# A change to a kernel

A Trainium2 kernel in raw Bass. Each change is traced through the code before it is run; then its result is given, and at the end why.

## The inputs

From the reference program:

~~~python
D_MODEL = 2048
BATCH = 1
SEQ = 256
DEPTH = 2
MEM_LEN = 256
DN_HEADS = 8
DN_HEAD_DIM = 128
DN_WIDTH = DN_HEADS * DN_HEAD_DIM
DN_CONV = 4
DN_CHUNK = 64
CV_WIDTH = D_MODEL // 2
CV_KERNEL = 31
SB_HEADS = 16
SB_HEAD_DIM = D_MODEL // SB_HEADS
SB_WIDTH = SB_HEADS * SB_HEAD_DIM
SB_BLOCK = 128
MEM_HEADS = 4
MEM_HEAD_DIM = D_MODEL // 8
MEM_WIDTH = MEM_HEADS * MEM_HEAD_DIM
N_EVEN = (DEPTH + 1) // 2
N_ODD = DEPTH // 2
EVEN_IN = 3 * DN_WIDTH + DN_WIDTH + 2 * DN_HEADS + 2 * CV_WIDTH + CV_WIDTH + 2 * MEM_WIDTH
EVEN_MIX = DN_WIDTH + CV_WIDTH + MEM_WIDTH
ODD_IN = 3 * SB_WIDTH + SB_WIDTH + 2 * MEM_WIDTH
ODD_MIX = SB_WIDTH + MEM_WIDTH
EPS = 1e-6
kernel_name = "hybrid_deltanet_conformer_stickbreak_memory"
_drawn_inputs = setup_inputs
def setup_inputs(seed: int = 0) -> dict:
    key = jax.random.key(seed)
    ks = jax.random.split(key, 24)
    f32 = jnp.float32
    nrm = lambda k, shape, scale: jax.random.normal(k, shape, f32) * scale
    gain = lambda k, shape: 1.0 + 0.05 * jax.random.normal(k, shape, f32)
    dt = jnp.exp(jax.random.uniform(ks[9], (N_EVEN, DN_HEADS), f32,
                                    math.log(1e-3), math.log(1e-1)))
    return {
        "x": nrm(ks[0], (BATCH, SEQ, D_MODEL), 1.0),
        "mem": nrm(ks[1], (BATCH, MEM_LEN, D_MODEL), 1.0),
        "mem_norm_g": gain(ks[2], (D_MODEL,)),
        "w_mem_kv": nrm(ks[3], (D_MODEL, 2 * MEM_WIDTH), D_MODEL ** -0.5),
        "mem_k_norm_g": gain(ks[4], (MEM_HEAD_DIM,)),
        "ev_norm_g": gain(ks[5], (N_EVEN, D_MODEL)),
        "ev_w_in": nrm(ks[6], (N_EVEN, D_MODEL, EVEN_IN), D_MODEL ** -0.5),
        "ev_conv_qkv": nrm(ks[7], (N_EVEN, DN_CONV, 3 * DN_WIDTH), DN_CONV ** -0.5),
        "ev_a_log": jnp.log(jax.random.uniform(ks[8], (N_EVEN, DN_HEADS), f32, 1.0, 16.0)),
        "ev_dt_bias": dt + jnp.log(-jnp.expm1(-dt)),
        "ev_dn_norm_g": gain(ks[10], (N_EVEN, DN_HEAD_DIM)),
        "ev_dw_w": nrm(ks[11], (N_EVEN, CV_KERNEL, CV_WIDTH), CV_KERNEL ** -0.5),
        "ev_dw_b": nrm(ks[12], (N_EVEN, CV_WIDTH), 0.02),
        "ev_ln_g": gain(ks[13], (N_EVEN, CV_WIDTH)),
        "ev_ln_b": nrm(ks[14], (N_EVEN, CV_WIDTH), 0.02),
        "ev_q_norm_m": gain(ks[15], (N_EVEN, MEM_HEAD_DIM)),
        "ev_w_out": nrm(ks[16], (N_EVEN, EVEN_MIX, D_MODEL), EVEN_MIX ** -0.5),
        "od_norm_g": gain(ks[17], (N_ODD, D_MODEL)),
        "od_w_in": nrm(ks[18], (N_ODD, D_MODEL, ODD_IN), D_MODEL ** -0.5),
        "od_q_norm_c": gain(ks[19], (N_ODD, SB_HEAD_DIM)),
        "od_k_norm_c": gain(ks[20], (N_ODD, SB_HEAD_DIM)),
        "od_q_norm_m": gain(ks[21], (N_ODD, MEM_HEAD_DIM)),
        "od_w_out": nrm(ks[22], (N_ODD, ODD_MIX, D_MODEL), ODD_MIX ** -0.5),
    }
def setup_inputs(seed=0):
    import zlib
    import numpy as np
    out = dict(_drawn_inputs(seed))
    spreads = {}
    factors = {'mem_norm_g': 8.0,
     'mem_k_norm_g': 8.0,
     'ev_dn_norm_g': 2.912,
     'ev_dw_b': 6.547,
     'ev_ln_g': 4.456,
     'ev_ln_b': 8.0,
     'ev_q_norm_m': 8.0,
     'od_q_norm_c': 25.932,
     'od_k_norm_c': 24.667,
     'od_q_norm_m': 8.0}
    for name, (base, spread) in spreads.items():
        noise = np.random.default_rng([zlib.crc32(name.encode()), seed]).standard_normal(out[name].shape)
        drawn = base * np.exp(spread * noise) if base else spread * noise
        out[name] = __import__('jax').numpy.asarray(drawn.astype(out[name].dtype))
    for name, factor in factors.items():
        out[name] = (out[name] * factor).astype(out[name].dtype)
    return out
~~~

## The kernel

This version passes the check below. Parts that the changes do not touch are left out, as marked.

~~~python
import math
import concourse.bass as bass
from concourse import mybir
from contextlib import ExitStack
F32 = mybir.dt.float32
F32R = mybir.dt.float32r
BF16 = mybir.dt.bfloat16
ALU = mybir.AluOpType
ACT = mybir.ActivationFunctionType
AX = mybir.AxisListType
D = 2048
S = 256
T = 2
KT = D // 128
DNW, CVW, MW, SBW = 1024, 1024, 1024, 2048
H_DN, H_MEM, H_SB = 8, 4, 16
EPS = 1e-6
NEG = -1.0e30
CONV, TAPS = 4, 31
# ... lines 20 to 25 left out
JOBS = []
# ... lines 27 to 47 left out
F_OA, F_MEM, F_OB, F_OM, F_H, F_ODD = 16, 24, 40, 48, 56, 72
# ... lines 49 to 69 left out
    before = [m for m in range(n) if SLOT[m] == SLOT[n]]
# ... lines 71 to 79 left out
NVEC = _n
# ... lines 81 to 91 left out
def make_plan(last_job):
    placed = []
    def stream(k, pos, items):
        for step, cost in items:
            if step == "at":
                pos = max(pos, cost)
                continue
            if step == "wait":
                pos += cost
                continue
            placed.append((int(pos), k, len(placed), step))
            pos += cost
        return pos
    def after(j):
        return CH0[j + 1] + 3
    def deltanet(g):
# ... lines 108 to 112 left out
        s += [("wait", 1), (("dnB", h0 + 3), 1), (("dnV", g), 2), (("dnR", g), 2.2)]
# ... lines 114 to 123 left out
        return s, last + [("wait", 1)] + [(("d7", h), 2 - 1.2 * g) for h in range(h0, h0 + 4)]
# ... lines 125 to 131 left out
    stream(0, RING + 1, [(("baw", 0), 1), (("ba", 0), 2), (("bat", 0), 4), (("bas", 0), 0)])
# ... lines 133 to 144 left out
    conv = [(("glu", 0), 1)] + [(("gT", ct), 1) for ct in range(4)]
    conv += [(("conv", q), CONV_STEP[0]) for q in range(26)] + [("at", start + 15)]
    conv += [(("conv", q), CONV_STEP[1]) for q in range(26, 32)]
    conv += [("at", after(J_GLU[1] + 1)), (("glu", 1), 1)] + [(("gT", ct), 1) for ct in range(4, 8)]
    conv += [(("conv", q), CONV_STEP[2]) for q in range(32, 64)]
    p = stream(2, after(J_GLU[0] + 1), conv)
# ... lines 151 to 158 stand in the diff
    stream(4, oa + 1, [(("mqs", i), 1) for i in range(2)])
    p = stream(4, after(J_MEM) + 1, [(("mks", 0), 4.5)] + [(("mkT", dt), .5) for dt in range(4)])
    p = stream(4, after(J_MEM + 1), [(("mks", 1), 2.5)] + [(("mkT", dt), .5) for dt in range(4, 8)])
    p = stream(4, p, [(("mqT", dt), .5) for dt in range(8)])
    def attend(n0):
        s = [(("mas", n0), 2)]
        for n in range(n0, n0 + 4):
            s += [(("mat", n), 0)] + ([(("mas", n + 1), 1 if n > n0 else 1.6)] if n < n0 + 3 else [("wait", 1)])
# ... lines 167 to 169 left out
    for k in range(8):
        stream(5, CH0[J_OA] + k // 2 - 2, [(("mf", F_OA + k), 0)])
        stream(5, CH0[J_OB] + k // 2 - 3, [(("mf", F_OB + k), 0)])
        stream(5, CH0[J_OM] + k // 2 - 1, [(("mf", F_OM + k), 0)])
        stream(5, CH0[J_MEM] + k - 2, [(("xt", F_MEM + 2 * k), 0), (("xt", F_MEM + 2 * k + 1), 0)])
# ... lines 175 to 212 left out
def prog(nc, x, mem, vecs, w, a_log, dt_bias, out, last_job=len(JOBS)):
# ... lines 214 to 217 left out
    with ctx:
        def sb(name, shape, dt=F32):
            return ctx.enter_context(nc.sbuf_tensor(name, shape, dt))
        def sem(name):
            return ctx.enter_context(nc.semaphore(name))
# ... lines 223 to 230 left out
        cvr = sb("cvr", [128, 10, S])
        mix = sb("mix", [128, 24, S])
        scr = sb("scr", [128, 1024])
        ident = sb("ident", [128, 128])
        ones = sb("ones", [128, 128])
        negones = sb("negones", [128, 128])
        upto = sb("upto", [128, 128])
        negfrom = sb("negfrom", [128, 128])
        after01 = sb("after01", [128, 128])
        shut = sb("shut", [128, 2, 128], BF16)
# ... lines 241 to 247 stand in the diff
        ba = sb("ba", [128, T, 2 * H_DN])
        alog = sb("alog", [128, H_DN])
        dtb = sb("dtb", [128, H_DN])
# ... lines 251 to 276 left out
        cflat = cvr[:, :, :].rearrange("p a s -> p (a s)")
# ... lines 278 to 297 left out
        vrow = pflat[:, 0:512].rearrange("p (a n) -> p a n", a=4)
# ... lines 299 to 305 left out
        M = [psum(f"mixer{i}") for i in range(4)]
# ... lines 307 to 322 left out
        s_const = sem("constants_made")
# ... lines 324 to 354 left out
        s_rows = sem("dn_rows_copied")
# ... lines 356 to 385 left out
        s_gt = sem("glu_stored")
        s_cv = sem("conv_taps")
        s_mup = sem("ln_sum")
# ... lines 389 to 394 stand in the diff
        s_xn = sem("ln_normalised")
        s_ly = sem("ln_affine")
        s_lt = sem("ln_tanh")
# ... lines 398 to 400 left out
        s_z = sem("gates_stored")
        s_mqs = sem("mq_squares")
# ... lines 403 to 434 left out
        s_dveq = sem("vector_own_steps")
        s_poolq = sem("gpsimd_own_steps")
        def evac_done(j):
            if j in ADDED:
                return s_evD, ADDED.index(j) + 1
# ... lines 440 to 458 stand in the diff
            par = (i // 7) % 2
            return {"first": (s_vt, 1), "vec": (s_vt, 2), "xt": (s_xl, i + 1), "ba": (s_bac, 1), "bat": (s_ba, 1), "bas": (s_gc, 1),
                    "dnT": (s_silu, 2 * i + 2),
                    "dnB": (s_nrm, i + 1), "dnR": (s_rows, i + 1), "dnG": (s_aq, i + 1),
# ... lines 463 to 469 stand in the diff
        last_user, bank_free = {}, {}
        for st, i in [("first", 0)] + plan:
            bank_free[st, i] = [read(*last_user[b]) for b in banks(st, i) if b in last_user]
# ... lines 473 to 532 left out
        mm = nc.tensor.matmul
        act = nc.scalar.activation
        vec = nc.vector
# ... lines 536 to 540 left out
        def _(sp):
            def load_chunk(c):
                j = JOB_OF[c]
                name, r0, c0, _, _ = JOBS[j]
# ... lines 545 to 572 left out
        def _(gp):
            own = [0]
            def link(ins):
                own[0] += 1
                ins.then_inc(s_poolq, 1)
                gp.wait_ge(s_poolq, own[0])
            def keep(t, pattern, base, mult, op, fill):
                link(nc.gpsimd.affine_select(out=t, in_=t, compare_op=op, fill=fill, base=base,
                                             pattern=pattern, channel_multiplier=mult))
            link(nc.gpsimd.memset(ident[:, :], 0.0))
            nc.gpsimd.affine_select(out=ident[:, :], in_=ident[:, :], compare_op=ALU.not_equal, fill=1.0, base=0,
                                    pattern=[[-1, 128]], channel_multiplier=1).then_inc(s_const, 1)
            for t, v in ((identb, 0.0), (ones, 1.0), (negones, -1.0), (upto, 1.0), (negfrom, -1.0), (after01, 1.0),
                         (mhalf, -0.5)):
# ... lines 587 to 592 stand in the diff
            keep(shut[:, 0, :], [[1, 128]], 0, -1, ALU.is_gt, NEG)
            keep(shut[:, 1, :], [[1, 128]], 0, -1, ALU.is_ge, NEG)
            for l in range(7):
                h = 1 << l
                nb = 64 // h
                v = level[:, l, :].rearrange("p (b c r) -> p b c r", b=nb, c=2)[:, :, 1, :]
                link(nc.gpsimd.memset(v, 1.0))
                keep(v, [[-2 * h, nb], [0, h]], 0, 1, ALU.is_ge, 0.0)
                keep(v, [[2 * h, nb], [0, h]], h - 1, -1, ALU.is_ge, 0.0)
            nc.gpsimd.affine_select(out=after01[:, :], in_=after01[:, :], compare_op=ALU.is_gt, fill=0.0, base=0,
                                    pattern=[[1, 128]], channel_multiplier=-1).then_inc(s_const, 1)
            gp.wait_ge(s_const, 2)
# ... lines 605 to 609 left out
            def do_dnB(h):
# ... lines 611 to 614 left out
                nc.gpsimd.tensor_tensor(scr[:, 0:512].rearrange("p (c s) -> p c s", c=2), k, k, ALU.mult).then_inc(s_sq, 1)
# ... lines 616 to 641 left out
            def do_sbn(g):
# ... lines 643 to 645 left out
                for c in range(2):
                    v = pflat[:, 1024 * c:1024 * c + 1024].rearrange("p (a n) -> p a n", n=128)
                    nc.gpsimd.tensor_tensor(v, v, brs[:, g, 8 * c:8 * c + 8].unsqueeze(2).broadcast_to([128, 8, 128]),
                                            ALU.mult).then_inc(s_sbn, 1)
            def do_sbz(h):
                gp.wait_ge(s_sbsp, h + 1)
                v = spz.rearrange("p (a n) -> p a n", a=3)[:, 0:3:2, :]
                nc.gpsimd.tensor_tensor(v, v, after01[:, :].unsqueeze(1).broadcast_to([128, 2, 128]), ALU.mult
                                        ).then_inc(s_sbmk, 1)
            steps = {"rstd": do_rstd, "dnB": do_dnB, "dnG": do_dnG, "d4x": do_d4x, "d6": do_d6, "sbn": do_sbn,
                     "sbz": do_sbz, "mqs": lambda i: mq_power(i, order[i]), "mks": lambda i: mq_power(4 + i, order[4 + i])}
# ... lines 657 to 660 left out
        def _(sc):
            own = [0]
            def link(ins):
                own[0] += 1
                ins.then_inc(s_actq, 1)
                sc.wait_ge(s_actq, own[0])
            def split(c):
                sc.wait_ge(s_raw[c % RAWS], 16 * (c // RAWS + 1))
                if c >= RING:
                    sc.wait_ge(s_pe, c - RING + 1)
                if c == 2 * RING - 1:
                    sc.wait_ge(s_bap, 1)
# ... lines 673 to 681 stand in the diff
            def do_evac(j):
                if j in ADDED:
                    return
                src = 0 if j < J_OA else 1 if j < J_OB else 2
# ... lines 686 to 692 left out
                for t in range(T):
# ... lines 694 to 697 left out
                    ins = act(dst, pj[j % 2][t][:, :], ACT.Copy, scale=rstd[:, src, t:t + 1])
# ... lines 699 to 702 left out
            def do_xt(n):
                sc.wait_ge(s_xp, turned(n))
                fill_wait(n)
                act(xhi[:, SLOT[n], :], M[banks("xt", n)[0]][:, 0:S], ACT.Copy, scale=xt_gain(n)).then_inc(s_xh, 1)
            def do_mf(n):
                sc.wait_ge(*mix_ready(n))
                fill_wait(n)
                act(xhi[:, SLOT[n], :], mix[:, mix_tile(n), :], ACT.Copy).then_inc(s_xh, 1)
# ... lines 711 to 724 left out
            def do_baw(_):
                sc.wait_ge(s_small, 48)
                sc.wait_ge(s_pe, RING)
                act(bah, wba, ACT.Copy).then_inc(s_wbh, 1)
            def do_ba(_):
                sc.wait_ge(s_bap, 1)
                act(bar, M[0][0:16, 0:S], ACT.Copy).then_inc(s_bac, 1)
            def do_bat(_):
# ... lines 733 to 738 left out
                act(beta[:, :, :], ba[:, :, 0:H_DN], ACT.Tanh, scale=0.5).then_inc(s_baA, 1)
# ... lines 740 to 762 left out
            def do_dnB(h):
# ... lines 764 to 767 left out
                act(tok[:, h % 4, :, :], M[2][:, 0:384].rearrange("p (c n) -> p c n", c=3), ACT.Copy).then_inc(s_tok, 1)
# ... lines 769 to 782 left out
            def do_d4x(i):
                pr, l = divmod(i, 7)
                g, par = divmod(pr, 2)
                if l:
                    sc.wait_ge(s_x1p[par], 7 * g + l + 1)
                    act(ofx[:, par, :, :], M[0][:, :].rearrange("p (m n) -> p m n", m=4), ACT.Copy).then_inc(s_x1[par], 1)
            def do_d5a(h):
                sc.wait_ge(s_5ap, h + 1)
                act(dw[h % 2][:, 0, :], M[0][:, 0:128], ACT.Copy).then_inc(s_5a, 1)
            def do_d5b(h):
# ... lines 793 to 795 left out
                act(dw[h % 2][:, 1, :], M[1][:, 0:128], ACT.Copy)
                act(tok[:, h % 4, 0, :], M[1][:, 128:256], ACT.Copy).then_inc(s_5b, 1)
            def do_d5c(h):
# ... lines 799 to 802 left out
                act(dw[h % 2][:, 3, :], M[2][:, 128:256], ACT.Copy, scale=ex[:, g, 2, 2 * hl + 1:2 * hl + 2]).then_inc(s_5cA, 1)
            def do_d5d(h):
                sc.wait_ge(s_5dp, h + 1)
                act(dw[h % 2][:, 2, :], M[0][:, 0:128], ACT.Copy).then_inc(s_5d, 1)
            def do_d5e(h):
                g, hl = h // 4, h % 4
                sc.wait_ge(s_5e, h + 1)
                for t in range(T):
                    ins = act(dw[h % 2][:, 1 + t, :], tok[:, hl, t, :], ACT.Square, accum_out=oss[:, g, 2 * hl + t:2 * hl + t + 1])
                ins.then_inc(s_oss, 1)
            def do_d7(h):
                sc.wait_ge(s_owp, h + 1)
                act(mix[:, h, :], M[2][:, 0:S], ACT.Copy, scale=gain("ev_dn_norm_g", 0)).then_inc(s_mixa, 1)
# ... lines 816 to 818 left out
                act(b, b, ACT.Tanh, scale=0.5).then_inc(s_glt, 1)
            def do_gT(ct):
                sc.wait_ge(s_gtp, ct + 1)
# ... lines 822 to 834 stand in the diff
            def do_lno(ct):
                sc.wait_ge(s_ly, ct + 1)
                if ct >= 2:
                    sc.wait_ge(s_mixb, ct - 1)
                act(cvr[:, 8 + ct % 2, :], cvr[:, ct, :], ACT.Tanh, scale=0.5).then_inc(s_lt, 1)
            def do_zT(n):
# ... lines 841 to 851 left out
                act(mix[:, kt, :], M[3][:, 0:S], ACT.Copy)
                act(M[3][:, S:2 * S], M[3][:, 0:S], ACT.Tanh, scale=0.5).then_inc(s_zc, 1)
            def squares(i):
# ... lines 855 to 859 left out
                if order[i] > 1:
                    sc.wait_ge(s_mqs, order[i] - 1)
# ... lines 862 to 866 left out
                ins.then_inc(s_mqs, 1)
# ... lines 868 to 872 left out
            def do_mkT(dt):
                sc.wait_ge(s_mkp, dt + 1)
                sc.wait_ge(s_ss, 2)
                act(kmt[:, dt, :], M[dt % 2][:, 0:S], ACT.Copy, scale=gain("mem_k_norm_g", dt % 2)).then_inc(s_mkT, 1)
# ... lines 877 to 885 left out
            def do_mat(n):
# ... lines 887 to 889 left out
                act(probt, M[1][:, :].rearrange("p (m s) -> p m s", m=2), ACT.Copy).then_inc(s_pt, 1)
            def do_sbn(g):
                for c in range(2):
# ... lines 893 to 899 left out
                    act(scr[:, :], pflat[:, 1024 * c:1024 * c + 1024], ACT.Square).then_inc(s_sbs, 1)
            def do_tab(_):
                sc.preload_act_table_set("natural_log_exp_and_others")
            def do_sbT(h):
# ... lines 904 to 909 left out
                act(qk[:, h % 4, 1, :], M[0][:, S:2 * S], ACT.Copy, scale=gain("od_k_norm_c", 0)).then_inc(s_sbT, 1)
# ... lines 911 to 941 left out
            act(vt[:, 0:16], M[0][:, 0:16], ACT.Copy).then_inc(s_vt, 1)
# ... lines 943 to 947 left out
        def _(ve):
            own = [0]
            def link(ins):
                own[0] += 1
                ins.then_inc(s_dveq, 1)
                ve.wait_ge(s_dveq, own[0])
            def split(c):
                ve.wait_ge(s_hi, c + 1)
                vec.tensor_tensor(wlo[:, c % RING, :, :], raw[:, c % RAWS, :, :], whi[:, c % RING, :, :].bitcast(F32),
                                  ALU.subtract).then_inc(s_lo, 1)
# ... lines 958 to 977 left out
            def do_mf(n):
                ve.wait_ge(s_xh, n + 1)
                vec.tensor_tensor(xlo[:, SLOT[n], :], mix[:, mix_tile(n), :],
                                  xhi[:, SLOT[n], :].bitcast(F32), ALU.subtract).then_inc(s_xl, 1)
            def do_rstd(src):
                ve.wait_ge(s_ss, src + 1)
                vec.tensor_scalar(ssq[:, src, :], ssq[:, src, :], 1.0 / D, EPS, ALU.mult, ALU.add).then_inc(s_ms, 1)
            def do_baw(_):
                ve.wait_ge(s_wbh, 1)
                vec.tensor_tensor(bal, wba, bah.bitcast(F32), ALU.subtract).then_inc(s_wbl, 1)
            def do_bat(_):
                ve.wait_ge(s_ba, 1)
                ve.wait_ge(s_small, 48)
                vec.tensor_tensor(gu[:, :, :], ba[:, :, H_DN:2 * H_DN],
                                  dtb[:, :].unsqueeze(1).broadcast_to([128, T, H_DN]), ALU.add).then_inc(s_baD, 1)
# ... lines 993 to 1010 left out
            def do_dnC(h):
                ve.wait_ge(s_tap, h + 1)
                n = 9 * h
                for r in range(1, CONV):
                    for c in range(3):
# ... lines 1016 to 1019 left out
                        vec.scalar_tensor_tensor(out=y[:, r:], in0=dn_source(c)[:, 0:S - r], scalar=vt[:, col:col + 1],
                                                 in1=y[:, r:], op0=ALU.mult, op1=ALU.add).then_inc(s_cv4, 1)
                        n += 1
            def do_dnU(h):
                ve.wait_ge(s_th, h + 1)
                y = ykqv[:, h % 4, :, :]
                vec.scalar_tensor_tensor(out=y[:, 0:2, :], in0=M[0][:, :].rearrange("p (c s) -> p c s", c=2), scalar=1.0,
                                         in1=y[:, 0:2, :], op0=ALU.add, op1=ALU.mult).then_inc(s_silu, 1)
                vec.scalar_tensor_tensor(out=y[:, 2, :], in0=M[1][:, 0:S], scalar=1.0, in1=y[:, 2, :],
                                         op0=ALU.add, op1=ALU.mult).then_inc(s_silu, 1)
# ... lines 1030 to 1033 left out
            def do_dnV(g):
                hs = slice(4 * g, 4 * g + 4)
                ve.wait_ge(s_nrm, 4 * g + 4)
                vec.tensor_scalar(hln[:, g, :, :], nrm[:, hs, :], 4 * EPS, None, ALU.add).then_inc(s_lnq, 1)
# ... lines 1038 to 1040 left out
                link(vec.tensor_scalar(hln[:, g, :, :], hln[:, g, :, :], -0.5, None, ALU.mult))
# ... lines 1042 to 1047 left out
                vec.tensor_tensor(cc[:, g, :, :], lk, gc, ALU.subtract)
                link(vec.tensor_tensor(e(0), lk, gc, ALU.add))
                vec.tensor_tensor(e(0), e(0), lb, ALU.add)
                vec.tensor_tensor(e(1), cc[:, g, :, :], gl, ALU.add)
                vec.tensor_copy(e(2), gc)
# ... lines 1053 to 1059 stand in the diff
                ve.wait_ge(s_eq, h + 1)
                v = aq[:, 2 * (h % 4):2 * (h % 4) + 2, :, :].rearrange("p m c n -> p (m c n)")
                vec.tensor_tensor(v, M[0][:, :], v, ALU.mult).then_inc(s_aq, 1)
            def do_d4x(i):
                pr, l = divmod(i, 7)
                g, par = divmod(pr, 2)
                if l == 0:
                    ve.wait_ge(s_x1p[par], 7 * g + 1)
                    eye = ident[:, :].unsqueeze(1).broadcast_to([128, 4, 128])
                    vec.tensor_tensor(tinv[:, par, :, :], eye, M[0][:, :].rearrange("p (m n) -> p m n", m=4), ALU.subtract)
                    vec.tensor_tensor(tinvt[:, par, :, :], eye, ofx[:, par, :, :], ALU.subtract).then_inc(s_t[par], 1)
            def do_d4y(i):
# ... lines 1072 to 1079 left out
                if l < 6:
                    vec.tensor_tensor(t0, t0, m1, ALU.subtract)
                vec.tensor_tensor(t1, t1, m2, ALU.subtract).then_inc(s_t[par], 1)
            def do_d5c(h):
# ... lines 1084 to 1086 left out
                vec.scalar_tensor_tensor(out=tok[:, hl, 2, :], in0=M[2][:, 0:128], scalar=nks[:, g, 2 * hl + 1:2 * hl + 2],
                                         in1=tok[:, hl, 2, :], op0=ALU.mult, op1=ALU.add).then_inc(s_5c, 1)
            def do_d5e(h):
                ve.wait_ge(s_5ep, h + 1)
                vec.tensor_tensor(tok[:, h % 4, 1, :], dw[h % 2][:, 3, :], M[1][:, 0:128], ALU.add).then_inc(s_5e, 1)
            def do_d6(g):
                ve.wait_ge(s_oss, 4 * g + 4)
                sq = ex[:, g, 3, :]
                link(vec.tensor_tensor(oms[:, g, :], oss[:, g, :], sq, ALU.mult))
                link(vec.tensor_tensor(oms[:, g, :], oms[:, g, :], sq, ALU.mult))
                vec.tensor_scalar(oms[:, g, :], oms[:, g, :], 1.0 / 128, EPS, ALU.mult, ALU.add).then_inc(s_oms, 1)
# ... lines 1098 to 1109 left out
            def do_glu(i):
                ve.wait_ge(s_glt, i + 1)
                a = proj[:, PSLOT[J_GLU[i]], :, :]
                vec.scalar_tensor_tensor(out=a, in0=proj[:, PSLOT[J_GLU[i] + 1], :, :], scalar=1.0, in1=a, op0=ALU.add,
                                         op1=ALU.mult).then_inc(s_glu, 1)
            def do_conv(i):
                pr, q = divmod(i, 16)
                for k in range(4 * q, min(4 * q + 4, 2 * TAPS)):
                    d, ct = k // 2, 2 * pr + k % 2
                    n = 2 * TAPS * pr + k
                    c, gsrc = cvr[:, ct, :], cvr[:, ct + 2, :]
                    col = V_DW + 8 * (TAPS - 1 - d) + ct
                    if d == 0:
                        if pr:
                            ve.wait_ge(s_cv, 2 * TAPS * pr)
                        ve.wait_ge(s_gt, ct + 1)
                        ins = vec.tensor_scalar(c, gsrc, vt[:, col:col + 1], gain("ev_dw_b", ct), ALU.mult, ALU.add)
                    else:
                        ve.wait_ge(s_cv, n - 1)
                        ins = vec.scalar_tensor_tensor(out=c[:, d:], in0=gsrc[:, 0:S - d], scalar=vt[:, col:col + 1],
# ... lines 1130 to 1140 stand in the diff
                link(vec.reciprocal(r, r))
                v = cvr[:, 0:8, :]
                vec.tensor_tensor(v, v, r.unsqueeze(1).broadcast_to([128, 8, S]), ALU.mult).then_inc(s_xn, 1)
            def do_lno(ct):
                ve.wait_ge(s_xn, 1)
                c = cvr[:, ct, :]
                vec.tensor_scalar(c, c, gain("ev_ln_g", ct), gain("ev_ln_b", ct), ALU.mult, ALU.add).then_inc(s_ly, 1)
                ve.wait_ge(s_lt, ct + 1)
                ve.wait_ge(s_z, ct + 1)
                link(vec.scalar_tensor_tensor(out=c, in0=cvr[:, 8 + ct % 2, :], scalar=1.0, in1=c, op0=ALU.add, op1=ALU.mult))
                v = mix[:, 8 + ct, :]
                vec.scalar_tensor_tensor(out=v, in0=c, scalar=0.25, in1=v, op0=ALU.mult, op1=ALU.mult).then_inc(s_mixb, 1)
            def do_zT(n):
                ve.wait_ge(s_zc, n + 1)
                v = mix[:, zsource(n)[3], :]
                vec.scalar_tensor_tensor(out=v, in0=M[3][:, S:2 * S], scalar=1.0, in1=v, op0=ALU.add, op1=ALU.mult
                                         ).then_inc(s_z, 1)
            mq_n = [0]
            def mean_squares(i):
                mq_n[0] += 1
                n = mq_n[0]
                ve.wait_ge(s_mqs, n)
                vec.tensor_scalar(qss[:, i, :], qss[:, i, :], 1.0 / 256, EPS, ALU.mult, ALU.add).then_inc(s_mqm, 1)
                ve.wait_ge(s_mqr, n)
            def do_mqs(i):
# ... lines 1166 to 1186 left out
            def do_mao(m):
                ve.wait_ge(s_maop, m + 1)
                ve.wait_ge(s_z, (8 if m < 8 else 32) + m % 8 + 1)
# ... lines 1190 to 1193 left out
            def do_sbn(g):
                for c in range(2):
                    ve.wait_ge(s_sbs, 2 * g + c + 1)
                    vec.tensor_reduce(bss[:, g, 8 * c:8 * c + 8], scr[:, :].rearrange("p (a n) -> p a n", n=128),
                                      AX.X, ALU.add).then_inc(s_sbr, 1)
                ve.wait_ge(s_sbr, 2 * g + 2)
                vec.tensor_scalar(bss[:, g, :], bss[:, g, :], 1.0 / 128, EPS, ALU.mult, ALU.add).then_inc(s_sbm, 1)
            def do_sbz(h):
# ... lines 1202 to 1204 left out
                vec.scalar_tensor_tensor(out=spz, in0=M[1][:, 0:384], scalar=0.0, in1=absz, op0=ALU.max, op1=ALU.add
                                         ).then_inc(s_sbsp, 1)
            def do_sbo(h):
                ve.wait_ge(s_sbop, h + 1)
                ve.wait_ge(s_z, 16 + h + 1)
                v = mix[:, h, :]
                vec.scalar_tensor_tensor(out=v, in0=M[2][:, 0:S], scalar=0.5, in1=v, op0=ALU.mult, op1=ALU.mult
                                         ).then_inc(s_sbo, 1)
            steps = {"split": split, "evac": do_evac, "xt": do_xt, "mf": do_mf, "rstd": do_rstd,
                     "baw": do_baw, "bat": do_bat, "bas": do_bas,
# ... lines 1215 to 1221 stand in the diff
                if st in steps:
                    steps[st](i)
        @block.tensor
        def _(pe):
            def take(st, i):
                for q in bank_free[st, i]:
                    pe.wait_ge(*q)
            def three(out_, k, t, hi, lo, first, last):
                xh, xl = xhi[:, k, 128 * t:128 * t + 128], xlo[:, k, 128 * t:128 * t + 128]
                mm(out_, xh, hi, start=first, stop=False)
                mm(out_, xh, lo, start=False, stop=False)
                return mm(out_, xl, hi, start=False, stop=last)
# ... lines 1234 to 1247 left out
            def turn(dst, src):
                return nc.tensor.transpose(dst, src, ident[:, :])
            def do_xt(n):
# ... lines 1251 to 1253 left out
                elif n < F_OB:
                    src, k = memx, n - F_MEM
# ... lines 1256 to 1259 left out
                take("xt", n)
                for t in range(T):
                    ins = turn(M[banks("xt", n)[0]][:, 128 * t:128 * t + 128], src[:, t, 128 * k:128 * k + 128])
                ins.then_inc(s_xp, 1)
            def do_vec(_):
# ... lines 1265 to 1271 stand in the diff
                pe.wait_ge(s_xl, 16)
                take("ba", 0)
                for k in range(KT):
                    for a, b in ((bah, xhi), (bal, xhi), (bah, xlo)):
                        ins = mm(M[0][0:16, 0:S], a[:, k, :], b[:, k, :], start=(k == 0 and a is bah and b is xhi),
                                 stop=(k == KT - 1 and b is xlo))
                ins.then_inc(s_bap, 1)
            def do_bat(_):
                pe.wait_ge(s_bac, 1)
                take("bat", 0)
                for t in range(T):
                    ins = nc.tensor.transpose(M[1][:, 16 * t:16 * t + 16], bar[:, 128 * t:128 * t + 128], ident[0:16, 0:16])
                ins.then_inc(s_batp, 1)
            def do_bas(_):
                pe.wait_ge(s_const, 2)
                pe.wait_ge(s_baD, 3)
                take("bas", 0)
                g = gl_in[:, :, :].rearrange("p t h -> p (t h)")
                mm(M[2][:, 0:16], upto[:, :], g, start=True, stop=True)
                mm(M[2][:, 16:32], ones[:, :], g, start=True, stop=True).then_inc(s_gcp, 1)
            def do_dnT(h):
                g = h // 4
                pe.wait_ge(*evac_done(J_V[g]))
                take("dnT", h)
# ... lines 1296 to 1300 left out
            def do_dnB(h):
                pe.wait_ge(s_silu, 2 * h + 2)
                take("dnB", h)
                pe.wait_ge(s_sq, h + 1)
                for a in range(4):
                    ins = mm(M[2][:, 384 + a:385 + a], scr[:, 128 * a:128 * a + 128], ones[:, 0:1], start=True, stop=True)
# ... lines 1307 to 1311 left out
            def do_dnR(g):
                pe.wait_ge(s_ei, g + 1)
                take("dnR", g)
                turn(M[1][0:24, 0:128], ei[:, g, 0:3, :].rearrange("p a m -> p (a m)")).then_inc(s_rp, 1)
            def do_dnG(h):
                g, hl = h // 4, h % 4
                pe.wait_ge(s_rows, g + 1)
                take("dnG", h)
                for t in range(T):
                    tc = slice(128 * t, 128 * t + 128)
                    mm(M[0][:, 256 * t:256 * t + 256].rearrange("p (c n) -> p c n", c=2), ykqv[:, hl, 0, tc],
                       ykqv[:, hl, 0:2, tc], start=True, stop=True)
                for t in range(T):
                    mm(M[1][:, 256 * t:256 * t + 256], identb[:, :], shut[:, :, :].rearrange("p c n -> p (c n)"),
                       start=(t == 0), stop=False, skip_group_check=True)
# ... lines 1327 to 1333 stand in the diff
                pr, l = divmod(i, 7)
                g, par = divmod(pr, 2)
                pe.wait_ge(s_of[par], 7 * g + l + 1)
                if l:
                    pe.wait_ge(s_t[par], 7 * g + l)
                take("d4x", i)
                for m in range(4):
                    ins = mm(M[0][:, 128 * m:128 * m + 128], ofx[:, par, m, :], tinv[:, par, m, :] if l else ident[:, :],
                             start=True, stop=True)
                ins.then_inc(s_x1p[par], 1)
            def do_d4y(i):
# ... lines 1345 to 1349 left out
                take("d4y", i)
                for m in range(4):
                    m1, m2 = (M[b][:, 64 * m:64 * m + 64].rearrange("p (b r) -> p b r", r=1 << l) for b in (1, 2))
                    x0, t1 = (v[:, par, m, :].rearrange("p (b c r) -> p b c r", c=2, r=1 << l) for v in (ofx, tinvt))
                    if l < 6:
                        mm(m1, tinvt[:, par, m, :], x0[:, :, 0, :], start=True, stop=True)
                    ins = mm(m2, ofx[:, par, m, :], t1[:, :, 1, :], start=True, stop=True)
# ... lines 1357 to 1359 left out
            def do_d5a(h):
# ... lines 1361 to 1363 left out
                mm(M[0][:, 0:128], inverse(h, 0), tok[:, h % 4, 1, :], start=True, stop=True).then_inc(s_5ap, 1)
            def do_d5b(h):
                pe.wait_ge(s_5a, h + 1)
                take("d5b", h)
                mm(M[1][:, 0:128], tok[:, h % 4, 0, :], dw[h % 2][:, 0, :], start=True, stop=True)
                mm(M[1][:, 128:256], aq[:, 2 * (h % 4), 1, :], dw[h % 2][:, 0, :], start=True, stop=True).then_inc(s_5bp, 1)
            def do_d5c(h):
                pe.wait_ge(s_5b, h + 1)
                take("d5c", h)
                mm(M[2][:, 0:128], ykqv[:, h % 4, 0, 128:256], dw[h % 2][:, 1, :], start=True, stop=True)
                mm(M[2][:, 128:256], ykqv[:, h % 4, 1, 128:256], dw[h % 2][:, 1, :], start=True, stop=True).then_inc(s_5cp, 1)
            def do_d5d(h):
                pe.wait_ge(s_5c, h + 1)
                take("d5d", h)
                mm(M[0][:, 0:128], inverse(h, 1), tok[:, h % 4, 2, :], start=True, stop=True).then_inc(s_5dp, 1)
            def do_d5e(h):
                pe.wait_ge(s_5d, h + 1)
                take("d5e", h)
                mm(M[1][:, 0:128], aq[:, 2 * (h % 4) + 1, 1, :], dw[h % 2][:, 2, :], start=True, stop=True).then_inc(s_5ep, 1)
            def do_d7(h):
                pe.wait_ge(s_ow, 2 * h + 2)
                take("d7", h)
# ... lines 1386 to 1388 left out
            def do_gT(ct):
                i = ct // 4
                pe.wait_ge(s_glu, i + 1)
                take("gT", ct)
                for t in range(T):
# ... lines 1394 to 1408 stand in the diff
                take("zT", n)
                for t in range(T):
                    ins = turn(M[3][:, 128 * t:128 * t + 128], proj[:, slot, t, 128 * col:128 * col + 128])
                ins.then_inc(s_zp, 1)
            def do_mqT(dt):
                i = dt // 4
                pe.wait_ge(*evac_done(MQJOB[i]))
                take("mqT", dt)
# ... lines 1417 to 1420 left out
            def do_mkT(dt):
                i = dt // 4
                pe.wait_ge(s_mks, i + 1)
                take("mkT", dt)
# ... lines 1425 to 1428 left out
            def do_mas(n):
# ... lines 1430 to 1432 left out
                take("mas", n)
# ... lines 1434 to 1464 left out
            def do_sbz(h):
                pe.wait_ge(s_sbT, h + 1)
                take("sbz", h)
                q, k = qk[:, h % 4, 0, :], qk[:, h % 4, 1, :]
                mm(M[1][:, 0:S], k[:, 0:128], q[:, 0:S], start=True, stop=False, skip_group_check=True)
                mm(M[1][:, S:384], k[:, 128:S], q[:, 128:S], start=False, stop=False, skip_group_check=True
                   ).then_inc(s_sbzp, 1)
            def do_sbc(h):
                pe.wait_ge(s_sbmk, h + 1)
                for a, b, lhs, rhs in ((0, 256, negfrom, spz[:, 0:256]), (256, 384, negfrom, spz[:, 256:384]),
                                       (128, 256, negones, spz[:, 256:384]), (0, 128, identb, shut[:, 0, :]),
                                       (256, 384, identb, shut[:, 0, :])):
                    ins = mm(M[1][:, a:b], lhs[:, :], rhs, start=False, stop=(a == 256), skip_group_check=True)
                ins.then_inc(s_sbcp, 1)
            def do_sbo(h):
                pe.wait_ge(s_sbW, h + 1)
                pe.wait_ge(*evac_done(J_ODIN + 4 * (h // 4) + 2))
                take("sbo", h)
                v = proj[:, 2, :, 128 * (h % 4):128 * (h % 4) + 128]
                mm(M[2][:, 0:S], v[:, 0, :], wts[:, 0:256], start=True, stop=False, skip_group_check=True)
                mm(M[2][:, 128:S], v[:, 1, :], wts[:, 256:384], start=False, stop=True, skip_group_check=True
                   ).then_inc(s_sbop, 1)
# ... lines 1487 to 1493 stand in the diff
            pe.wait_ge(s_gain, 16)
            nc.tensor.transpose(M[0][:, 0:16], vrow[0:16, 0, :], ident[0:16, 0:16]).then_inc(s_vp, 1)
            for st, i in plan:
# ... lines 1497 to 1502 left out
def kernel(**inputs):
# ... lines 1504 to 1513 left out
    def vecs(vrow):
        rows = []
        for name, n in VEC:
            v = d[name]
            v = v[0, :] if len(v.shape) == 2 else v
            rows.append((vrow[VCOL[name]:VCOL[name] + n, 0, :], v.rearrange("(k p) -> k p", p=128)))
        rows.append((vrow[0:96, 1, :], d["ev_conv_qkv"][0, :, :].rearrange("k (c p) -> (k c) p", p=128)))
# ... lines 1521 to 1528 left out
~~~

## The check

Each version is built for the chip and then run in the instruction-level simulator with its race detector on. The run must end, and the outputs must be finite and agree with the reference within bounds. A version can fail by a data race, a semaphore race, a deadlock, NaN or inf, wrong values, a read of memory that it has not written, or a refusal by the build. The simulator fills memory that was never written with NaN and refuses most reads of bytes that still belong to an earlier tile. The race detector takes semaphore waits and drains, with what follows from them, as order. Queue order serves between TensorE's matmuls and transposes, except in the row-tile case below; on another engine it does not order a compute instruction's write after an earlier compute instruction's read, whatever the distance. It also counts as data races, when nothing orders them, two engines on one PSUM bank and 32-partition quadrant, reads included; two matmuls from different row tiles of one tiling mode into one bank and quadrant; and two Pool instructions in which different Q7 cores both read or both write the same 16 partitions, the cores being counted from each operand's start partition. A wait on an engine's compute instruction covers its earlier compute instructions. Most reads of SBUF or PSUM bytes last written under another tensor's name are refused, padding included.

## Change 1, to the kernel above

~~~diff
--- before.py
+++ after.py
@@ -151,8 +151,7 @@
     stream(3, max(after(J_ZB + 1), int(inverted) + 1), [(("zT", n), 1) for n in range(8)])
     p = stream(2, p, [(("lnm", 0), 2)])
     p = int(p) + 1
-    stream(2, p, [(("lnv", ct), 0) for ct in range(8)])
-    p = stream(2, p, [(("lnr", 0), 4)])
+    p = stream(2, p, [(("lnv", a), .5) for a in range(4)] + [(("lnr", 0), 4)])
     q = stream(3, max(after(J_ZM), oa, p), [(("zT", n), 1) for n in range(8, 12)])
     q = stream(3, max(after(J_ZM + 1), q), [(("zT", n), 1) for n in range(12, 16)])
     p = stream(2, q, [(("lno", ct), .8) for ct in range(8)])
@@ -241,7 +240,8 @@
         identb = sb("identb", [128, 128], BF16)
         vt = sb("vt", [128, NV])
         qgain = sb("qgain", [128, 1])
-        rows = sb("rows", [24, 2, 128])
+        rows = sb("rows", [128, 2, 128], F32R)
+        pick = sb("pick", [128, 24], F32R)
         ssq = sb("ssq", [128, 3, T])
         rstd = sb("rstd", [128, 3, T])
         mhalf = sb("mhalf", [128, 16])
@@ -389,6 +389,8 @@
         s_mu = sem("ln_mean")
         s_xc = sem("ln_centred")
         s_lsq = sem("ln_squares")
+        s_cvs = sem("ln_channel_sums")
+        s_lss = sem("ln_square_channel_sums")
         s_lvp = sem("ln_square_sums")
         s_var = sem("ln_variance")
         s_std = sem("ln_std")
@@ -440,19 +442,17 @@
             return s_evA, COPIED.index(j) + 1
         def banks(step, i):
             if step == "xt":
-                return [i % 3 if F_MEM <= i < F_OB else i % 4]
+                return [i % 3 if i < F_OB else i % 4]
             if step in ("mqT", "mkT"):
                 return [i % 2]
             if step == "mao":
                 return [2 + i % 2]
             if step == "d4y":
                 return [] if i % 7 == 0 else ([1, 2] if i % 7 < 6 else [2])
-            if step == "lnv":
-                return [3] if i == 0 else []
-            return {"first": [0], "vec": [0], "ba": [0], "bat": [1], "bas": [2], "dnT": [0, 1], "dnB": [2], "dnR": [1], "dnG": [0, 1],
+            return {"first": [0], "vec": [3], "ba": [0], "bat": [1], "bas": [2], "dnT": [0, 1], "dnB": [2], "dnR": [1], "dnG": [0, 1],
                     "d4x": [0],
                     "d5a": [0], "d5b": [1], "d5c": [2], "d5d": [0], "d5e": [1], "d7": [2], "gT": [3], "zT": [3],
-                    "lnm": [3], "mas": [0], "mat": [1], "sbT": [0], "sbz": [1], "sbo": [2]}.get(step, [])
+                    "lnm": [3], "lnr": [3], "mas": [0], "mat": [1], "sbT": [0], "sbz": [1], "sbo": [2]}.get(step, [])
         def inv_count(i):
             return 7 * (i // 14) + i % 7 + 1
         def read(step, i):
@@ -463,7 +463,7 @@
                     "d4x": (s_t[par], inv_count(i)) if i % 7 == 0 else (s_x1[par], 6 * (i // 14) + i % 7),
                     "d4y": (s_t[par], inv_count(i)), "d5a": (s_5a, i + 1), "d5b": (s_5b, i + 1),
                     "d5c": (s_5c, i + 1), "d5d": (s_5d, i + 1), "d5e": (s_5e, i + 1), "d7": (s_mixa, i + 1),
-                    "gT": (s_gt, i + 1), "zT": (s_z, i + 1), "lnm": (s_mu, 1), "lnv": (s_var, 1),
+                    "gT": (s_gt, i + 1), "zT": (s_z, i + 1), "lnm": (s_mu, 1), "lnr": (s_var, 1),
                     "mqT": (s_mqT, i + 1), "mkT": (s_mkT, i + 1), "mas": (s_exp, i + 1), "mat": (s_pt, i + 1),
                     "mao": (s_mao, i + 1), "sbT": (s_sbT, i + 1), "sbz": (s_sbW, i + 1),
                     "sbo": (s_sbo, i + 1)}[step]
@@ -587,6 +587,7 @@
                 link(nc.gpsimd.memset(t[:, :], v))
             link(nc.gpsimd.memset(shut[:, :, :], 0.0))
             link(nc.gpsimd.memset(level, 0.0))
+            link(nc.gpsimd.memset(rows[:, :, :].bitcast(F32), 0.0))
             keep(identb[:, :], [[-1, 128]], 0, 1, ALU.not_equal, 1.0)
             keep(upto[:, :], [[1, 128]], 0, -1, ALU.is_ge, 0.0)
             keep(negfrom[:, :], [[-1, 128]], 0, 1, ALU.is_ge, 0.0)
@@ -673,9 +674,9 @@
                 act(whi[:, c % RING, :, :], raw[:, c % RAWS, :, :], ACT.Copy).then_inc(s_hi, 1)
             def do_vec(_):
                 sc.wait_ge(s_vp, 2)
-                act(vt[:, 16:NVEC], M[0][:, 16:NVEC], ACT.Copy)
+                act(vt[:, 16:NVEC], M[3][:, 16:NVEC], ACT.Copy)
                 for a, n in ((1, 96), (2, 128), (3, 120)):
-                    ins = act(vt[:, 128 * a:128 * a + n], M[0][:, 128 * a:128 * a + n], ACT.Copy)
+                    ins = act(vt[:, 128 * a:128 * a + n], M[3][:, 128 * a:128 * a + n], ACT.Copy)
                 ins.then_inc(s_vt, 1)
                 sc.wait_ge(s_vt, 2)
                 act(qgain[:, :], gain("od_q_norm_c", 0), ACT.Copy, scale=128.0 ** -0.5)
@@ -822,13 +823,12 @@
                 act(cvr[:, ct + 2, :], M[3][:, 0:S], ACT.Copy, scale=0.5).then_inc(s_gt, 1)
             def do_lnm(_):
                 sc.wait_ge(s_mup, 1)
-                sc.wait_ge(s_mqs, 2)
                 act(scr[:, 0:S], M[3][:, 0:S], ACT.Copy, scale=1.0 / CVW).then_inc(s_mu, 1)
-            def do_lnv(ct):
+            def do_lnv(a):
                 sc.wait_ge(s_xc, 1)
-                if ct >= 2:
-                    sc.wait_ge(s_lvp, ct - 1)
-                act(cvr[:, 8 + ct % 2, :], cvr[:, ct, :], ACT.Square).then_inc(s_lsq, 1)
+                if a >= 1:
+                    sc.wait_ge(s_lss, a)
+                act(cvr[:, 8:10, :], cvr[:, 2 * a:2 * a + 2, :], ACT.Square).then_inc(s_lsq, 1)
             def do_lnr(_):
                 sc.wait_ge(s_var, 1)
                 act(scr[:, S:2 * S], scr[:, S:2 * S], ACT.Sqrt).then_inc(s_std, 1)
@@ -1053,7 +1053,13 @@
                 vec.tensor_scalar(e(3), lq, -0.5 * math.log(128.0), None, ALU.add).then_inc(s_ei, 1)
             def do_dnR(g):
                 ve.wait_ge(s_rp, g + 1)
-                vec.tensor_copy(rows[:, g, :], M[1][0:24, 0:128]).then_inc(s_rows, 1)
+                if g == 0:
+                    ve.wait_ge(s_const, 2)
+                    vec.tensor_copy(pick[:, :], ident[:, 0:24])
+                    link(vec.tensor_copy(pick[32:56, :], ident[0:24, 0:24]))
+                link(vec.tensor_copy(rows[0:24, g, :], M[1][0:24, 0:128]))
+                vec.tensor_tensor(rows[32:56, g, :], M[1][0:24, 0:128], rows[0:24, g, :].bitcast(F32), ALU.subtract
+                                  ).then_inc(s_rows, 1)
                 ve.wait_ge(s_ex, g + 1)
                 link(vec.tensor_scalar(nks[:, g, :], ex[:, g, 0, :], -1.0, None, ALU.mult))
             def do_dnG(h):
@@ -1130,11 +1136,22 @@
                                                        in1=c[:, d:], op0=ALU.mult, op1=ALU.add)
                     ins.then_inc(s_cv, 1)
             def do_lnm(_):
+                ve.wait_ge(s_cv, 8 * TAPS)
+                ve.wait_ge(s_mqs, 2)
+                vec.tensor_reduce(scr[:, 0:S], cvr[:, 0:8, :].rearrange("p a s -> p s a"), AX.X, ALU.add).then_inc(s_cvs, 1)
                 ve.wait_ge(s_mu, 1)
                 v = cvr[:, 0:8, :]
                 vec.tensor_tensor(v, v, scr[:, 0:S].unsqueeze(1).broadcast_to([128, 8, S]), ALU.subtract).then_inc(s_xc, 1)
+            def do_lnv(a):
+                ve.wait_ge(s_lsq, a + 1)
+                acc, sq = scr[:, 512:1024], cflat[:, 8 * S:10 * S]
+                if a == 0:
+                    vec.tensor_copy(acc, sq).then_inc(s_lss, 1)
+                else:
+                    ve.wait_ge(s_lss, a)
+                    vec.tensor_tensor(acc, acc, sq, ALU.add).then_inc(s_lss, 1)
             def do_lnr(_):
-                ve.wait_ge(s_lvp, 8)
+                ve.wait_ge(s_lvp, 1)
                 r = scr[:, S:2 * S]
                 vec.tensor_scalar(r, M[3][:, 0:S], 1.0 / CVW, EPS, ALU.mult, ALU.add).then_inc(s_var, 1)
                 ve.wait_ge(s_std, 1)
@@ -1215,7 +1232,7 @@
                      "za": do_za, "dnC": do_dnC,
                      "dnU": do_dnU, "dnB": do_dnB, "dnV": do_dnV, "dnR": do_dnR, "dnG": do_dnG, "d4x": do_d4x,
                      "d4y": do_d4y, "d5c": do_d5c, "d5e": do_d5e, "d6": do_d6, "gate": do_gate, "glu": do_glu,
-                     "conv": do_conv, "lnm": do_lnm, "lnr": do_lnr, "lno": do_lno, "zT": do_zT, "mqs": do_mqs,
+                     "conv": do_conv, "lnm": do_lnm, "lnv": do_lnv, "lnr": do_lnr, "lno": do_lno, "zT": do_zT, "mqs": do_mqs,
                      "mks": do_mks, "mas": do_mas, "mao": do_mao, "sbn": do_sbn, "sbz": do_sbz, "sbo": do_sbo}
             ve.wait_ge(s_vt, 1)
             for st, i in plan:
@@ -1265,7 +1282,7 @@
                 pe.wait_ge(s_vrow, 16 * 14)
                 take("vec", 0)
                 for a, n in enumerate((NVEC, 96, 128, 120)):
-                    ins = nc.tensor.transpose(M[0][:, 128 * a:128 * a + n], vrow[0:n, a, :], ident[0:n, 0:n])
+                    ins = nc.tensor.transpose(M[3][:, 128 * a:128 * a + n], vrow[0:n, a, :], ident[0:n, 0:n])
                 ins.then_inc(s_vp, 1)
             def do_ba(_):
                 pe.wait_ge(s_wbl, 1)
@@ -1327,7 +1344,7 @@
                     for c in range(2):
                         o = 256 * t + 128 * c
                         r = 16 * c + 2 * hl + t
-                        ins = mm(M[1][:, o:o + 128], ident[0:24, r:r + 1].broadcast_to([24, 128]), rows[:, g, :],
+                        ins = mm(M[1][:, o:o + 128], pick[:, r:r + 1].broadcast_to([128, 128]), rows[:, g, :],
                                  start=False, stop=True, skip_group_check=True)
                 ins.then_inc(s_gp, 1)
             def do_d4x(i):
@@ -1394,15 +1411,15 @@
                     ins = turn(M[3][:, 128 * t:128 * t + 128], proj[:, PSLOT[J_GLU[i]], t, 128 * (ct % 4):128 * (ct % 4) + 128])
                 ins.then_inc(s_gtp, 1)
             def do_lnm(_):
-                pe.wait_ge(s_cv, 8 * TAPS)
+                pe.wait_ge(s_cvs, 1)
                 take("lnm", 0)
-                for ct in range(8):
-                    ins = mm(M[3][:, 0:S], ones[:, :], cvr[:, ct, :], start=(ct == 0), stop=(ct == 7))
-                ins.then_inc(s_mup, 1)
-            def do_lnv(ct):
-                pe.wait_ge(s_lsq, ct + 1)
-                take("lnv", ct)
-                mm(M[3][:, 0:S], ones[:, :], cvr[:, 8 + ct % 2, :], start=(ct == 0), stop=(ct == 7)).then_inc(s_lvp, 1)
+                mm(M[3][:, 0:S], ones[:, :], scr[:, 0:S], start=True, stop=True).then_inc(s_mup, 1)
+            def do_lnr(_):
+                pe.wait_ge(s_lss, 4)
+                take("lnr", 0)
+                for a in range(2):
+                    ins = mm(M[3][:, 0:S], ones[:, :], scr[:, 512 + S * a:512 + S * a + S], start=(a == 0), stop=(a == 1))
+                ins.then_inc(s_lvp, 1)
             def do_zT(n):
                 j, slot, col, _ = zsource(n)
                 pe.wait_ge(*evac_done(j))
@@ -1487,7 +1504,7 @@
             steps = {"chunk": do_chunk, "xt": do_xt, "vec": do_vec, "ba": do_ba, "bat": do_bat, "bas": do_bas,
                      "dnT": do_dnT, "dnB": do_dnB, "dnR": do_dnR,
                      "dnG": do_dnG, "d4x": do_d4x, "d4y": do_d4y, "d5a": do_d5a, "d5b": do_d5b, "d5c": do_d5c,
-                     "d5d": do_d5d, "d5e": do_d5e, "d7": do_d7, "gT": do_gT, "lnm": do_lnm, "lnv": do_lnv,
+                     "d5d": do_d5d, "d5e": do_d5e, "d7": do_d7, "gT": do_gT, "lnm": do_lnm, "lnr": do_lnr,
                      "zT": do_zT, "mqT": do_mqT, "mkT": do_mkT, "mas": do_mas, "mat": do_mat, "mao": do_mao,
                      "sbT": do_sbT, "sbz": do_sbz, "sbc": do_sbc, "sbo": do_sbo}
             pe.wait_ge(s_const, 1)
~~~

### Trace

1. Diff in order.
   - Plan: eight `lnv` become four, then `lnr`.
   - `rows` becomes F32R [128,2,128], and `pick` F32R [128,24] is new.
   - `s_cvs` and `s_lss` are new.
   - `banks`: `xt` below F_OB uses i%3, `vec` moves to bank 3, `lnr` takes bank 3, `lnv` takes none. `read` names `lnr`.
   - Pool memsets `rows` through an F32 view.
   - ACT `do_vec` reads M[3], `do_lnm` loses its `s_mqs` wait, `do_lnv` squares two channel tiles at a time.
   - Vector `do_dnR` builds `pick` and a hi/lo `rows`. Vector `do_lnm` gains a reduce, and `do_lnv` accumulates in scr[:,512:1024].
   - PE: `do_vec` writes M[3], `dnG` uses `pick`, `lnm` is one matmul, `lnr` is two.

2. Plan and indices. `(("lnv", a), .5) for a in range(4)` covers tiles 2a and 2a+1: 0,1 first, 4,5 at a=2, 6,7 at a=3. That is all eight. The Vector table gains `lnv`, and the PE table swaps `lnv` for `lnr`. `glu` has no PE entry either, so the plan already holds steps that an engine lacks.

3. Banks. Can `vec` in M[3] meet an earlier user? `xt` takes i from 0..15 and 24..39, all below F_OB=40, so it uses banks 0, 1 and 2 only. The later gT user of bank 3 takes `(s_vt, 2)`, after the ACT copies. The old wait of `vec` for the earlier user of bank 0 is no longer needed, since `vec` is not in bank 0. ACT waits `s_vp` at 1, then 2; one in-order PE raises it. Nothing is left open here.

4. `lnm`. Vector waits `s_cv` 248; conv yields 4×62=248. It then waits `s_mqs` 2, reduces cvr[:,0:8] into scr[:,0:256] and raises `s_cvs` to 1. PE reads that, `s_mup` reaches 1, ACT overwrites scr[:,0:256] with the mean, `s_mu` reaches 1, and Vector subtracts in place. The Vector write over its own earlier reduce input is ordered through PE and ACT. Could the moved `s_mqs` wait hang? ACT previously waited for it in its own queue at the same step, and Vector waited for ACT's `s_mu`, so both increments precede lnm in ACT's queue. PE now waits behind it too, through `s_cvs`; the evacuations feeding those squares are in lines left out.

5. Is scr free when the reduce writes it? dnB puts squares in scr[:,0:512], which PE reads. Vector's `do_dnV` waits `s_nrm` 4g+4, so the g=1 call waits for 8, if it stands before lnm. The plan lines for that are left out; the old step wrote the same scr bytes after the same conv.

6. `lnv`. At a=0 ACT waits `s_xc`, after conv's last reads of cvr 8 and 9, squares two tiles and sets `s_lsq` to 1. Vector copies 512 columns to acc; `s_lss` becomes 1. At a=1 ACT waits `s_lss` 1, then Vector waits `s_lsq` 2 and `s_lss` 1 and adds. At a=3 `s_lss` ends at 4. Both read-after-write and reuse of cvr[:,8:10] carry waits.

7. `lnr`. PE waits 4, takes bank 3, and accumulates scr columns 512..767 then 768..1023 with start on the first and stop on the second. `s_lvp` becomes 1, matching Vector's wait. `s_var` frees the bank for the next zT. No zT can fall between the two matmuls. The sum over 1024 channels is complete.

8. `dnG` values. r = 16c+2hl+t has maximum 16+6+1=23. `pick[:, :]` copies ident[:,0:24], giving ones at partitions 0..23 and zeros elsewhere; the second copy puts ones at 32..55. Row r of hi and row 32+r of lo are selected, and hi+lo restores the value. Partitions 24..31 and 56..127 of `rows` are zero from the Pool memset. That memset is linked before the second `s_const` increment, and Vector waits `s_const` 2. No uninitialised byte enters the contraction.

9. Operand legality. The subtract has one PSUM input and one SBUF input, both from partition 0, with output from 32. The Trainium skill's VectorE page treats the output quadrant separately from the inputs, and the PSUM page allows one PSUM input. The contraction is 128×128 into M[1], within one bank. The memset writes F32R storage through an F32 view; the Trainium skill does not say whether a build rejects such a producer. This remains a lesser doubt.

10. Ordering inside `do_dnR`. The first trip, g=0, issues `vec.tensor_copy(pick[:, :], ident[:, 0:24])` without increment or wait. Directly after it comes `link(vec.tensor_copy(pick[32:56, :], ident[0:24, 0:24]))`. Both write pick[32:56], 24 partitions × 96 bytes. Is there order between the two writes? `link` does `ins.then_inc(s_dveq, 1)` and then waits, so its wait follows the second copy; it protects what comes later, not this pair. The earlier `s_const` wait precedes both. No drain stands between.

11. Does queue order on Vector close that? The check takes waits and drains as order and grants queue order to TensorE. The Trainium skill's VectorE page warns that its pipeline drain does not make a same-engine read-after-write safe; its held-instruction model would delay the second copy, as the output quadrant moves from 0 to 1, but that is silicon start behaviour, not a wait. The code gives a hint: ACT's `squares` makes ACT wait on `s_mqs`, which ACT itself raises (`if order[i] > 1: sc.wait_ge(s_mqs, order[i] - 1)`), and the old ACT `do_lnm` waited its own `s_mqs` 2 before writing scr. Those look like waits for overlapping writes of one engine, though the square lines are left out.

12. The remaining `rows` steps: the hi copy is linked before the subtract reads it, and `s_rows` on the subtract covers `pick` for PE. At g=1 `pick` is untouched.

13. Forecast. The layer-norm rewrite, banks and values close by their waits. The overlapping unlinked writes to `pick[32:56]` occur on every schedule and have no semaphore or drain between them, so a data race is the likeliest first failure. A detector that accepts same-engine write order would let the version pass; the F32 view memset is a smaller build risk.

Verdict before the run: it fails with a data race (chance of passing: 39 in 100).

### Result

The version failed with a data race.

~~~text
RaceCondition: Single-core race (core 0)
WRITE(pick) without proper synchronization with prior op WRITE(pick) which is DVE instruction #134, but this WRITE is only synchronized with DVE instructions through #131.
Prior Instruction I-4281 : DVE TensorCopy wait:S[constants_made]>=2 out=[dt.float32r@pick_set:[[24, 128], [1, 24]]] in=[dt.float32@ident_set:[[128, 128], [1, 24]]] 
Current Instruction I-4282 : DVE TensorCopy out=[dt.float32r@pick_set+768:[[24, 24], [1, 24]]] in=[dt.float32@ident_set:[[128, 24], [1, 24]]]  update:S[vector_own_steps]++1
~~~

## Trying a fix

Step 10 found this fault: I-4281, DVE #134, is the unlinked full `pick` copy. I-4282 writes at +768 = 32×24, the start of `pick[32:56]`, yet knows DVE only through #131. Linking the first copy supplies the missing wait.

~~~diff
--- before.py
+++ after.py
@@ -1056,5 +1056,5 @@
                 if g == 0:
                     ve.wait_ge(s_const, 2)
-                    vec.tensor_copy(pick[:, :], ident[:, 0:24])
+                    link(vec.tensor_copy(pick[:, :], ident[:, 0:24]))
                     link(vec.tensor_copy(pick[32:56, :], ident[0:24, 0:24]))
                 link(vec.tensor_copy(rows[0:24, g, :], M[1][0:24, 0:128]))
~~~

The second copy now starts only after `s_dveq` counts the first, so the two writes to `pick` are ordered. `link` keeps its own count, and no other engine is printed as waiting on that semaphore. The build has already accepted the F32R operands. The remaining risk is a later fault that the race hid, most likely in the use of `scr` around the layer norm, where the square lines are left out. Chance of passing: 84 in 100.

The patched version passed the check.

The run confirms that one added wait clears the race, with nothing hidden behind it in the check; the patched version was not run on a chip. The patch cures the fault that the check reports: a semaphore wait on the fill now stands before the partial copy. It acts on the first trip only and keeps the whole change. The doubt about `scr`, which rested on left-out lines, did not come true.

## Why change 1 failed

The deciding rule is the check's own: outside TensorE, queue order alone does not order these accesses; a semaphore wait or a drain must. Before the change no such pair existed: `do_dnR` wrote `rows` with one copy per `g`, each into its own `rows[:, g, :]`, and there was no `pick`.

On a chip, the Trainium skill's VectorE page has a model in which an instruction whose output starts in another quadrant than the last output to that memory is held until all earlier Vector instructions finish. The output start moves from partition 0 to 32, so by that model the copies land in order and only the checker objects. That page calls it a model without a vendor document, and the chip case is not run.

The trace in hindsight. The forecast was right, and step 10 decided it. Step 11 rightly separated the chip's held-instruction model from what the check counts as order. Step 3 is unsupported where it confines `xt` to indices below F_OB: `banks` keeps `i % 4` for `xt` at F_OB or above, which can name bank 3, and PE's `do_xt` has left-out lines after `elif n < F_OB:`. The run did not fail there, and the patched version keeps those banks. Steps 4, 5 and 11 lean partly on left-out lines: the evacuations behind the squares, the plan around `dnV`, and the body of `squares`. The result settles the doubt in step 13 about a detector that accepts same-engine write order: it does not accept it here. The patched version keeps the F32 view memset of `rows`, so the build doubt of step 9 is settled for this check.

To carry over. When two instructions of one engine other than TensorE write overlapping bytes, as a whole-tile fill and a partial overwrite do, check that a drain, or a wait that covers the first write, stands between the two; a wait after the second write does not order the pair.
